# A change to a kernel

A Trainium2 kernel in Tile. Each change is traced through the code before it is run; then its result is given, and at the end why.

## The inputs

From the reference program:

~~~python
D_MODEL = 1024
BATCH = 1
SEQ = 512
DEPTH = 1
PLE_DIM = 256
SSM_WIDTH = D_MODEL // 2
SSM_GROUP = 16
SSM_GROUPS = SSM_WIDTH // SSM_GROUP
SSM_STATE = 64
POOL_WIDTH = D_MODEL // 2
POOL_WINDOWS = (2, 4, 8, 16)
POOL_GROUPS = len(POOL_WINDOWS)
POOL_GROUP_DIM = POOL_WIDTH // POOL_GROUPS
N_BRANCHES = 2
IN_PROJ_WIDTH = SSM_WIDTH + POOL_WIDTH + N_BRANCHES * D_MODEL
N_EXPERTS = 32
TOP_K = 4
D_EXPERT = D_MODEL
SWIGLU_LIMIT = 7.0
SWIGLU_ALPHA = 1.702
EXPERT_BLOCK = 128
LN_EPS = 1e-5
DEEPNORM_ALPHA = (2.0 * DEPTH) ** 0.25
DEEPNORM_BETA = (8.0 * DEPTH) ** -0.25
kernel_name = "hybrid_s5_pool_moe_deepnorm"
~~~

The reference program's inputs, by name, type and shape:

~~~text
x: float32 [1, 512, 1024]
p: float32 [1, 1, 512, 256]
w_in: float32 [1, 1024, 3072]
ssm_lambda_re: float32 [1, 32, 64]
ssm_lambda_im: float32 [1, 32, 64]
ssm_log_step: float32 [1, 32]
ssm_b_re: float32 [1, 32, 64, 16]
ssm_b_im: float32 [1, 32, 64, 16]
ssm_c_re: float32 [1, 32, 16, 64]
ssm_c_im: float32 [1, 32, 16, 64]
ssm_d: float32 [1, 32, 16]
w_glu_val: float32 [1, 512, 1024]
w_glu_gate: float32 [1, 512, 1024]
w_pool_group: float32 [1, 4, 128, 128]
pool_scale: float32 [1, 512]
w_pool_proj: float32 [1, 512, 1024]
w_out: float32 [1, 1024, 1024]
ln1_g: float32 [1, 1024]
ln1_b: float32 [1, 1024]
w_router: float32 [1, 1024, 32]
b_router: float32 [1, 32]
w_gate: float32 [1, 32, 1024, 1024]
b_gate: float32 [1, 32, 1024]
w_up: float32 [1, 32, 1024, 1024]
b_up: float32 [1, 32, 1024]
w_down: float32 [1, 32, 1024, 1024]
b_down: float32 [1, 32, 1024]
w_ple_gate: float32 [1, 1024, 1024]
w_ple_proj: float32 [1, 256, 1024]
ln2_g: float32 [1, 1024]
ln2_b: float32 [1, 1024]
~~~

## The kernel

This version passes the check below. Parts that the changes do not touch are left out, as marked.

~~~python
import math
from contextlib import ExitStack
import numpy as np
import concourse.bacc as _bacc
import concourse.bass as bass
import concourse.tile as tile
from concourse import mybir
from concourse.bass_utils import run_bass_kernel_spmd
from concourse.masks import make_identity
F32 = mybir.dt.float32
F32R = mybir.dt.float32r
BF16 = mybir.dt.bfloat16
I32 = mybir.dt.int32
U32 = mybir.dt.uint32
AF = mybir.ActivationFunctionType
OP = mybir.AluOpType
AX = mybir.AxisListType
PSUM = bass.MemoryType.PSUM
DRAM = bass.MemoryType.DRAM
T, D, E, K = 512, 1024, 32, 4
G, PS, H = 32, 64, 16
SW = 512
GP = G // 2
L, NCH = 4, 128
WINDOWS = (2, 4, 8, 16)
ALPHA = 2.0 ** 0.25
EPS = 1e-5
LIMIT = 7.0
SW_ALPHA = 1.702
# ... lines 30 to 36 stand in the diff
PMAT = (4, 6, 7, 9)
QVEC = (0, 4, 10, 15)
QTAB = (2, 4, 9, 14)
QMAT = (3, 8, 11, 17)
QOUT = (4, 9, 14, 18)
QST = (5, 10, 15, 18)
QY = (8, 13, 17, 23)
def _fl(v):
    return float(np.float32(v))
def layer(tc, x, xT, pT, ssm, ssm_d, log_step, w_in, w_val, w_glg, w_pg, pscale, w_pp, w_out,
          ln1_g, ln1_b, w_r, b_r, w_gate, b_gate, w_up, b_up, w_down, b_down, w_pleg, w_plep,
# ... lines 48 to 50 left out
    with top:
        _layer(top, tc, nc, x, xT, pT, ssm, ssm_d, log_step, w_in, w_val, w_glg, w_pg, pscale, w_pp,
               w_out, ln1_g, ln1_b, w_r, b_r, w_gate, b_gate, w_up, b_up, w_down, b_down, w_pleg,
               w_plep, ln2_g, ln2_b, out, dbg or {})
def _layer(top, tc, nc, x, xT, pT, ssm, ssm_d, log_step, w_in, w_val, w_glg, w_pg, pscale, w_pp,
           w_out, ln1_g, ln1_b, w_r, b_r, w_gate, b_gate, w_up, b_up, w_down, b_down, w_pleg,
           w_plep, ln2_g, ln2_b, out, dbg):
    V = nc.vector
    S = nc.scalar
    P = nc.gpsimd
    TE = nc.tensor
    keep = top.enter_context(tc.tile_pool(name="keep", bufs=1))
    dram = top.enter_context(tc.tile_pool(name="dram", bufs=1, space=DRAM))
    psum = top.enter_context(tc.tile_pool(name="psum", bufs=1, space=PSUM))
    def acc():
        return psum.tile([128, 512], F32, tag="acc", name="acc", bufs=4)
    def sacc():
        return psum.tile([128, 512], F32, tag="ss", name="ss", bufs=2)
    def tps():
        return psum.tile([128, 512], F32, tag="tp", name="tp", bufs=2)
    def bc(ap, parts):
        return bass.AP(tensor=ap.tensor, offset=ap.offset, ap=[[0, parts]] + [list(q) for q in ap.ap])
    fring = {"pool": None}
# ... lines 74 to 79 left out
    def split(v, h, l, lo_eng=None):
        S.copy(h, v)
        (lo_eng or V).tensor_tensor(l, v, h.bitcast(F32), op=OP.subtract)
    def wtile(src, k0, kb, c0, ncol, lo_eng=None):
        v = load_raw(src, k0, kb, c0, ncol)
        hl = []
        for t_ in ("hi", "lo"):
            hl.append(fring["pool"].tile([128, 1024], F32R, tag=t_, name=t_, bufs=fring[t_]).rearrange("p (k c) -> p k c", k=kb))
# ... lines 88 to 90 left out
        TE.matmul(o, lhsT=lh, rhs=rh, start=start, stop=False)
        TE.matmul(o, lhsT=lh, rhs=rl, start=False, stop=False)
        TE.matmul(o, lhsT=ll, rhs=rh, start=False, stop=stop)
    ident = keep.tile([128, 128], F32, name="ident")
    make_identity(nc, ident)
    hd = dram.tile([T, D], F32, name="hd")
    lst = dram.tile([T * E, 4], I32, name="lst")
    acc_d = dram.tile([T, D], F32, name="acc_d")
    tab = dram.tile([N_CAND, 1], I32, name="tab")
    fpool = tc.alloc_tile_pool(name="front", bufs=1, side="right", reuse_waits="tile")
    fring.update(pool=tc.alloc_tile_pool(name="fring", bufs=1, side="right", reuse_waits="tile"), raw=5, hi=4, lo=4)
    mix = tc.alloc_tile_pool(name="mix", bufs=1, side="right", reuse_waits="tile")
    pbr = tc.alloc_tile_pool(name="pbr", bufs=1, side="right", reuse_waits="tile")
    sp = tc.alloc_tile_pool(name="ssm", bufs=1, reuse_waits="tile")
    xa = [[fpool.tile([128, 4, 512], F32R, tag=t_, name=t_, bufs=2) for t_ in ("ahi", "alo")] for _ in range(2)]
    xh = lambda k: xa[k // 4][0][:, k % 4]
    xl = lambda k: xa[k // 4][1][:, k % 4]
    v_u = sp.tile([128, GP, 2, L, H], F32, tag="vz", name="v_u", bufs=1)
    pj = [acc() for _ in range(L)]
    for kk in range(4):
        c_ = slice(2 * (kk % 2), 2 * (kk % 2) + 2)
        if kk == 0:
            rx, rw = (fring["pool"].tile([128, 2, 512], F32, tag="raw", name="raw", bufs=fring["raw"]) for _ in range(2))
            w_ = [fring["pool"].tile([128, 2, 512], F32R, tag=t_, name=t_, bufs=fring[t_]) for t_ in ("hi", "lo")]
# ... lines 115 to 120 left out
        else:
            split(load_raw(xT, 2 * kk, 2, 0, 512), xa[kk // 2][0][:, c_], xa[kk // 2][1][:, c_])
            w_ = wtile(w_in, 2 * kk, 2, 0, 512)
# ... lines 124 to 145 left out
    def ts(o, i, a, op, b=None, op1=None):
        if b is None:
            V.tensor_scalar(o, i, a, None, op0=op)
        else:
            V.tensor_scalar(o, i, a, b, op0=op, op1=op1)
        return o
    def tt(o, a, b, op):
        V.tensor_tensor(o, a, b, op=op)
        return o
    def stt(o, a, s, b, op0, op1):
        V.scalar_tensor_tensor(o, a, s, b, op0=op0, op1=op1)
        return o
# ... lines 158 to 194 left out
    em, ea = new(), new()
# ... lines 196 to 242 left out
    def cmul(ore, oim, ar, ai, br_, bi_, u1, u2, E_=V):
        E_.tensor_tensor(u1, ar, br_, op=OP.mult)
        E_.tensor_tensor(u2, ai, bi_, op=OP.mult)
        E_.tensor_tensor(ore, u1, u2, op=OP.subtract)
        E_.tensor_tensor(u1, ar, bi_, op=OP.mult)
        E_.tensor_tensor(u2, ai, br_, op=OP.mult)
        E_.tensor_tensor(oim, u1, u2, op=OP.add)
    for a_, b_ in ((1, 1), (2, 1), (2, 2)):
        o_ = a_ + b_
# ... lines 252 to 273 left out
    EB = 16
    eb = sp.tile([128, 2, GP, EB], F32, name="eb")
# ... lines 276 to 294 left out
        pt = tps()
# ... lines 296 to 301 left out
        for n0 in m0:
# ... lines 303 to 318 left out
    P.iota(cnt, pattern=[[1, 16]], base=1, channel_multiplier=0, allow_small_or_imprecise_dtypes=True)
# ... lines 320 to 338 left out
    cpy = lambda e: {"P": P.tensor_copy, "S": S.copy, "V": V.tensor_copy}[e]
# ... lines 340 to 342 left out
    def q_vec(hs):
# ... lines 344 to 349 left out
        for ri in range(2):
            for g2 in range(2):
                q_ = slice(g2 * 64, (g2 + 1) * 64)
# ... lines 353 to 357 left out
        for g2 in range(2):
            q_ = slice(g2 * 64, (g2 + 1) * 64)
# ... lines 360 to 377 left out
    def q_mat(hs):
# ... lines 379 to 381 left out
        for ri in range(2):
            wt = sp.tile([128, HG, 128], F32, tag=f"wt{ri}", name=f"wt{ri}", bufs=1)
            pt = tps()
# ... lines 385 to 388 left out
        kp = tps()
# ... lines 390 to 394 left out
        kk_ = sp.tile([32, HG, L, H], F32, tag="kk", name="kk", bufs=1)
# ... lines 396 to 398 left out
    def q_out(hs):
# ... lines 400 to 404 left out
        for ri in range(2):
            for g2 in range(2):
                q_ = slice(g2 * 64, (g2 + 1) * 64)
                cpy(ENG[2])(qm[ri][q_, :, g2], cp[q_, ri, :, 1:5])
    def q_state(hs):
# ... lines 410 to 416 left out
        v4 = lambda o: o.rearrange("p (g c) -> p g c", g=4)
# ... lines 418 to 434 left out
        tt(hre[:, :, 1:], hre[:, :, 1:], zr[:, :, c1], OP.subtract)
        tt(him[:, :, 1:], him[:, :, 1:], zi[:, :, c1], OP.add)
        Q[hs].update(h=(hre, him))
    def q_y(hs):
        hre, him = Q[hs]["h"]
        y_ = sacc()
        for g in range(HG):
            o = y_[:, g * 128:(g + 1) * 128]
# ... lines 443 to 448 left out
        y_ = y_.rearrange("c (g j h) -> c g j h", g=8, j=L)
        CG = 2.0 * math.sqrt(2.0 / math.pi)
        S.activation(z4, y_, AF.Square)
        ts(z4, z4, _fl(CG * 0.044715), OP.mult, _fl(CG), OP.add)
        tt(z4, y_, z4, OP.mult)
        S.activation(z4, z4, AF.Sigmoid)
        tt(z4, y_, z4, OP.mult)
    bp = mix.tile([128, 8, 512], F32, tag="bp", name="bp", bufs=1)
    def ev_gate_b(m, o):
        S.activation(bp[:, m - 16], o, AF.Sigmoid)
    def ev_gate_a(m, o):
        S.activation(ga[:, m - 8], o, AF.Sigmoid)
    def ev_pp(m, o):
# ... lines 462 to 480 stand in the diff
        pu = pus[g]
        src = pu
        sh = 1
        for lv in range(g + 1):
            dst = wa[:, lv % 2]
            V.tensor_copy(dst[:, :sh], src[:, :sh])
            V.tensor_tensor(dst[:, sh:], src[:, sh:], src[:, :512 - sh], op=OP.add)
            src = dst
            sh *= 2
        w_ = WINDOWS[g]
        oth = wa[:, (g + 1) % 2]
        tt(oth[:, :w_], src[:, :w_], cnt[:, :w_], OP.mult)
        tt(pu[:, :w_], oth[:, :w_], pu[:, :w_], OP.subtract)
        stt(pu[:, w_:], src[:, w_:], 1.0 / w_, pu[:, w_:], OP.mult, OP.subtract)
        S.copy(ph[:, 0], pu)
        tt(ph[:, 1], pu, ph[:, 0].bitcast(F32), OP.subtract)
        return ph
    def pool_mat(g, ph):
        pu = pus[g]
        o = tps()
        mm3(o, wgh[:, g], wgl[:, g], ph[:, 0], ph[:, 1], start=True, stop=True)
        S.activation(pu, o, AF.Copy, scale=psc[:, g:g + 1])
        S.copy(mh[:, g], pu)
        tt(ml[:, g], pu, mh[:, g].bitcast(F32), OP.subtract)
    gb_g = chan_major(w_in, 2, [4, 5], xh, xl, ev_gate_b)
    pp_g = chan_major(w_pp, 1, [0, 1], lambda k: mh[:, k], lambda k: ml[:, k], ev_pp)
    ga_g = chan_major(w_in, 2, [2, 3], xh, xl, ev_gate_a)
    PV = {}
    side = {}
    def at(slot, f, *a):
        side.setdefault(slot, []).append((f, a))
# ... lines 512 to 519 left out
    for slot in range(24):
# ... lines 521 to 524 left out
        g_, n_ = ((up_g, 1) if slot < 4 else (gb_g, 1) if slot < 12 else (pp_g, 2) if slot < 16 else (ga_g, 1))
        for _ in range(n_):
# ... lines 527 to 531 left out
    for kk in range(4):
        pt = tps()
# ... lines 534 to 536 left out
        pv = pt.rearrange("p (i c) -> p i c", i=L)
# ... lines 538 to 541 left out
    late = tc.alloc_tile_pool(name="late", bufs=1, reuse_waits="tile")
# ... lines 543 to 545 left out
    for mp in range(4):
        wv = wtile(w_val, 0, 4, mp * 256, 256)
        wg_ = wtile(w_glg, 0, 4, mp * 256, 256)
        for m in range(2):
            c_ = slice(m * 128, (m + 1) * 128)
            ov_, og = acc(), acc()
            for w_, o in ((wg_, og), (wv, ov_)):
                for k in range(4):
                    mm3(o, w_[0][:, k, c_], w_[1][:, k, c_], zhf(k), zlf(k), start=k == 0, stop=k == 3)
            mm = 2 * mp + m
            mo = [q_[:, mm % 4] for q_ in mg[mm // 4]]
            sg = gap.tile([128, 512], F32, tag="sg", name="sg", bufs=2)
            S.activation(sg, og, AF.Sigmoid)
# ... lines 559 to 561 left out
            split(sg, mo[0], mo[1])
    gap.release()
    mix.release()
    mide = tc.alloc_tile_pool(name="mide", bufs=1, side="right", reuse_waits="tile")
    mid = tc.alloc_tile_pool(name="mid", bufs=1, side="right", reuse_waits="tile")
    late2 = tc.alloc_tile_pool(name="late2", bufs=1, reuse_waits="tile")
    if "merged" in dbg:
        dm = dbg["merged"].rearrange("(k p) t -> p k t", p=128)
        for n0 in range(2):
            for m in range(4):
                sg = mid.tile([128, 512], F32, tag="sg", name="sg", bufs=4)
                tt(sg, mg[n0][0][:, m].bitcast(F32), mg[n0][1][:, m].bitcast(F32), OP.add)
                nc.sync.dma_start(dm[:, n0 * 4 + m], sg)
        mid.release()
        mide.release()
        late2.release()
        late.release()
# ... lines 579 to 585 stand in the diff
    pth = mid.tile([128, 2, 512], F32R, name="pth")
    ptl = mid.tile([128, 2, 512], F32R, name="ptl")
    bdn = mid.tile([3 * E, D], F32R, name="bdn")
    wdt = mid.tile([3 * E, T], F32R, name="wdt")
    hTs = [[fpool.tile([128, 4, 512], F32R, tag=t_, name=t_, bufs=2) for t_ in ("ahi", "alo")] for _ in range(2)]
    def bcast_row(pool, src, n, **kw):
        t_ = pool.tile([128, n], F32, **kw)
        nc.sync.dma_start(t_, bc(src, 128))
        return t_
    g1 = bcast_row(mid, ln1_g, D, tag="lng", name="g1", bufs=1)
    b1 = bcast_row(mid, ln1_b, D, tag="lnb", name="b1", bufs=1)
    brt = bcast_row(mide, b_r, E, name="brt")
    wr = fring["pool"].tile([128, 1024], F32, tag="raw", name="raw", bufs=fring["raw"])[:, :8 * E].rearrange("p (k e) -> p k e", k=8)
    nc.sync.dma_start(wr, w_r.rearrange("(k p) e -> p k e", p=128))
    wr2 = mide.tile([128, 8, 2, E], F32R, name="wr2")
    split(wr, wr2[:, :, 0], wr2[:, :, 1])
    w3 = mide.tile([128, 4, 3, E], F32R, name="w3")
    bdr = fring["pool"].tile([128, 1024], F32, tag="raw", name="raw", bufs=fring["raw"])
    for r_ in range(3):
        nc.sync.dma_start(bdr[r_ * E:(r_ + 1) * E], b_down)
    S.copy(bdn, bdr[:3 * E])
    tt(bdn[2 * E:], bdr[2 * E:3 * E], bdn[2 * E:].bitcast(F32), OP.subtract)
    xgs = [late.tile([128, D], F32, name=f"xg{i}") for i in range(2)]
    for v_ in xgs:
        P.memset(v_, 0.0)
    def ln_stats(rs):
        n_ = len(rs)
        pool, m_, t_, bufs = (late, 2, "ln", 2) if n_ < 3 else (mlow, 4, "l4", 1)
        st, mv, wk, iv_ = (pool.tile([128, *sh], dt_, tag=t_ + x_, name=t_ + x_, bufs=bufs) for sh, dt_, x_ in
                           (((m_, 2, 6), F32, "st"), ((m_, 2), F32, "mv"), ((6, m_), F32, "wk"), ((2, m_), I32, "i")))
# ... lines 616 to 620 left out
        v_, u_ = wk[:, 0, :n_], wk[:, 1, :n_]
# ... lines 622 to 624 left out
        y_ = iv_[:, 1, :n_].bitcast(F32)
        for i in range(3):
# ... lines 627 to 630 left out
            y_ = z_
# ... lines 632 to 635 left out
    def layer_norm(r, g_, b_, o):
        _, mv, y_ = ln_stats([r])
# ... lines 638 to 640 left out
    P.iota(ie, pattern=[[1, E]], base=0, channel_multiplier=0, allow_small_or_imprecise_dtypes=True)
# ... lines 642 to 646 left out
    one = mide.tile([128, 128], BF16, name="one")
    P.memset(one, 1.0)
    P.affine_select(out=tri, in_=one, pattern=[[1, 128]], compare_op=OP.is_gt, fill=0.0, base=0,
                    channel_multiplier=-1)
    mkz = mide.tile([128, 7, E], BF16, name="mkz")
    P.memset(mkz, 0.0)
    mk = mkz[:, 3:]
# ... lines 654 to 662 left out
    def route_mm():
        po = tps()
        for k in range(8):
            parts = [(po[:2 * E], wr2[:, k].rearrange("p a e -> p (a e)"), 0), (po[:E], wr2[:, k, 0], 1)]
# ... lines 667 to 671 left out
    def route_vec():
        pt = tps()
        for t_ in range(4):
            TE.transpose(pt[:, t_ * 64:(t_ + 1) * 64], RT["lt"][:, t_ * 128:(t_ + 1) * 128], ident[:2 * E, :2 * E])
        pv = pt[:, :256].rearrange("p (t a e) -> p t a e", t=4, a=2)
# ... lines 677 to 681 left out
        for t_ in range(4):
# ... lines 683 to 712 left out
        V.tensor_reduce(rk, o2, axis=AX.X, op=OP.add)
        stt(ri, rk, float(E), ixf, OP.mult, OP.add)
        scat = []
        for t_ in range(4):
            for k in range(K):
                q_ = P.indirect_dma_start(out=lst, out_offset=bass.IndirectOffsetOnAxis(ap=ri[:, t_, k:k + 1], axis=0),
# ... lines 719 to 728 left out
    def route_w():
        pt = tps()
        for t_ in range(4):
            TE.transpose(pt[:3 * E, t_ * 128:(t_ + 1) * 128], RT["w3"][:, t_].rearrange("p r e -> p (r e)").bitcast(F32), ident)
        S.copy(wdt, pt[:3 * E])
    WO, POS = {}, {}
# ... lines 735 to 737 left out
    def wout_mm(n0, i, t_):
        c_ = slice(t_ * 128, (t_ + 1) * 128)
        po, w_ = POS[n0], WO[n0]
# ... lines 741 to 746 left out
    def wout_x(n0, t_):
        xt = mid.tile([128, 512], F32, tag="sg", name="xt", bufs=4)
# ... lines 749 to 755 left out
    def ln_T(t_):
        c_ = slice(t_ * 128, (t_ + 1) * 128)
        for q4 in range(2):
            pt = tps()
# ... lines 760 to 762 left out
            pv = pt.rearrange("p (k c) -> p k c", k=4)
            split(pv, hTs[q4][0][:, :, c_], hTs[q4][1][:, :, c_])
    PW = {}
    def ple_w(n0):
        PW[n0] = [wtile(w_pleg, 2 * i, 2, n0 * 512, 512, P if n0 == 0 and i in (1,) else None) for i in range(4)]
    def ple_g(n0, t_):
        c_ = slice(t_ * 128, (t_ + 1) * 128)
        w_ = PW[n0]
        o = acc()
        order = (2, 3, 4, 5, 0, 1, 6, 7)
        for kx in order:
            hh, hl_ = (q_[:, kx % 4, c_] for q_ in hTs[kx // 4])
# ... lines 775 to 786 left out
    def ple_p(n0, t_, o):
        wp = PW["p", n0]
        c_ = slice(t_ * 128, (t_ + 1) * 128)
# ... lines 790 to 799 left out
        TE.matmul(o, lhsT=wdt[:, t_ * 128:(t_ + 1) * 128], rhs=bdn[:, n0 * 512:(n0 + 1) * 512], start=True, stop=True)
# ... lines 801 to 808 left out
        for t_ in range(4):
            wout_mm(0, i, t_)
    for t_ in range(4):
        wout_x(0, t_)
    wout_w(1)
    for t_ in range(4):
# ... lines 815 to 829 left out
    def raw_tile(dt_=F32):
        pool, tag, bufs = ring[rn[0] % RAWS]
        rn[0] += 1
        return pool.tile([128, 2, D], dt_, tag=tag, name="eraw", bufs=bufs)
    ring = [(late, "eraw", 5)] * 5
    pre_raw = []
    for n in range(len(ring)):
        r = raw_tile()
        nc.sync.dma_start(r, (w_gate, w_up)[n // 4][0].rearrange("(p k) c -> p k c", k=8)[:, 2 * (n % 4):2 * (n % 4) + 2])
# ... lines 839 to 852 stand in the diff
                             bounds_check=T - 1, oob_is_err=False)
    ple_g(0, 3)
    cn = mide.tile([128, 4, 3, E], BF16, name="cn")
    for r_ in range(3):
        V.tensor_copy(cn[:, :, r_], mk)
    NC_ = N_CAND
    cps = tps()[:NC_, :2]
    ones2 = one[:, 0:2]
    for t_ in range(4):
        TE.matmul(cps, lhsT=cn[:, t_].rearrange("p r e -> p (r e)"), rhs=ones2, start=t_ == 0, stop=t_ == 3)
    bi = mide.tile([128, 4], F32, name="bi")
    for r_ in range(3):
        V.memset(bi[r_ * E:(r_ + 1) * E, 0:1], 128.0 * (r_ + 1))
    ov = mide.tile([128, 2], BF16, name="ov")
    V.tensor_scalar(ov[:NC_], cps, bi[:NC_, 0:1], None, op0=OP.is_gt)
# ... lines 868 to 873 stand in the diff
    V.tensor_copy(bx[:NC_, 0:1], bi[:NC_, 1:2])
    V.tensor_copy(bx[:1, 2:3], pps[:1, 256:257])
    P.iota(bx[:NC_, 1:2], pattern=[[0, 1]], base=E, channel_multiplier=1)
    ple_wp(0)
    for t_ in range(4):
        ple_p(0, t_, sacc())
# ... lines 880 to 883 left out
    og = [acc() for _ in range(4)]
    order = (0, 1, 2, 3)
    for i in order:
# ... lines 887 to 893 left out
        if i == order[3]:
            for t_ in range(4):
                ple_p(1, t_, (tps if t_ < 2 else sacc)())
        for t_ in range(4):
            c_ = slice(t_ * 128, (t_ + 1) * 128)
            w2 = PW[1][i]
            for k in range(2):
                kx = 2 * i + k
                hh, hl_ = (q_[:, kx % 4, c_] for q_ in hTs[kx // 4])
                st, sp_ = i == order[0] and k == 0, i == order[3] and k == 1
                TE.matmul(og[t_], lhsT=hh, rhs=w2[0][:, k], start=st, stop=False)
                TE.matmul(og[t_], lhsT=hh, rhs=w2[1][:, k], start=False, stop=False)
                TE.matmul(og[t_], lhsT=hl_, rhs=w2[0][:, k], start=False, stop=sp_)
            if i == order[3]:
                gl = mid.tile([128, 512], F32, tag="sg", name="gl", bufs=4)
                S.activation(gl, og[t_], AF.Sigmoid)
                PW[1, t_] = gl
    for t_ in range(4):
        ple_mul(1, t_)
        base_out(1, t_)
    if "base" in dbg:
        for t_ in range(4):
            nc.sync.dma_start(dbg["base"][t_ * 128:(t_ + 1) * 128], hq[t_])
        nc.sync.dma_start(dbg["ls"], ls.rearrange("p e w -> p (e w)").bitcast(F32))
        mid.release()
        mide.release()
        late2.release()
        late.release()
        fring["pool"].release()
        fpool.release()
        return
    mid.release()
# ... lines 926 to 969 stand in the diff
        return g_
    def g_sig(g_):
        s_ = mlow.tile([128, 512], F32, tag="s", name="s", bufs=2)
        S.activation(s_, g_, AF.Sigmoid, scale=_fl(SW_ALPHA))
        return s_
    def u_clip(pu_):
# ... lines 976 to 1047 stand in the diff
        io = raw_tile()
        tk = mlow.tile([128, 2], F32, tag="nm", name="tk", bufs=2)
        V.tensor_copy(tk[:, 0:1], ls[:, E - 1, 0:1])
        P.iota(io[:, 0, :T], pattern=[[1, T]], base=0, channel_multiplier=0, allow_small_or_imprecise_dtypes=True)
        ts(oh[:, 0, :T], io[:, 0, :T], tk[:, 0:1], OP.is_equal)
        return {"oh": oh[:, 0, :T]}
    def tail_load(fin):
        fin["r"] = []
        for i in range(2):
            r2_ = raw_tile()
            for j in range(2):
                t_ = 2 * i + j
                nc.sync.dma_start(r2_[:, j], acc_d[t_ * 128:(t_ + 1) * 128])
                fin["r"].append(r2_[:, j])
        return load_gb()
    def tail(fin, gb):
        e = E - 1
        po = {}
        def combine(t_):
            po[t_] = [f_() for f_ in ((acc, acc), (sacc, sacc), (tps, tps), (acc, acc))[t_]]
            for n0 in range(2):
                c_ = slice(n0 * 512, (n0 + 1) * 512)
                if t_ % 2 == 0:
                    TE.matmul(po[t_][n0], lhsT=ident, rhs=fin["r"][t_][:, c_], start=True, stop=False)
                for i in range(2):
                    TE.matmul(po[t_][n0], lhsT=fin["oh"][:, t_ * 128:(t_ + 1) * 128], rhs=yh[:, i, c_],
                              start=t_ % 2 == 1 and i == 0, stop=i == 1)
        y_ = y_tile()
        yh = raw_tile(F32R)
        for n0 in range(2):
            c_ = slice(n0 * 512, (n0 + 1) * 512)
            y_out(y_, PY[e][n0], n0, ls[:, e])
            split(y_[:, c_], yh[:, 0, c_], yh[:, 1, c_])
        for t_ in range(4):
            combine(t_)
        scatter(y_, ls[:, e])
# ... lines 1084 to 1090 left out
        nm, mv, y_ = ln_stats([lambda t_=t_: row(t_) for t_ in range(4)])
        def post(t_):
            v_ = [fin["r"][t_][:, n0 * 512:(n0 + 1) * 512] for n0 in range(2)]
            g_, b_ = ([gb[:, i, n0 * 512:(n0 + 1) * 512] for n0 in range(2)] for i in range(2))
            S.activation(v_[1], po[t_][1], AF.Identity, bias=nm[:, t_:t_ + 1], scale=y_[:, t_:t_ + 1])
            P.tensor_tensor(v_[1], v_[1], g_[1], op=OP.mult)
            stt(v_[0], po[t_][0], mv[:, t_, 0:1], g_[0], OP.subtract, OP.mult)
            stt(v_[0], v_[0], y_[:, t_:t_ + 1], b_[0], OP.mult, OP.add)
            put = lambda n0: nc.sync.dma_start(out[0, t_ * 128:(t_ + 1) * 128, n0 * 512:(n0 + 1) * 512], v_[n0])
            put(0)
            return lambda: (tt(v_[1], v_[1], b_[1], OP.add), put(1))
        last = post(0)
        for t_ in range(1, 4):
            nxt = post(t_)
# ... lines 1105 to 1118 stand in the diff
            nc.sync.dma_start(gb[:, i], bc(v, 128))
        return gb
    with tc.manual_schedule():
# ... lines 1122 to 1130 stand in the diff
        P.indirect_dma_start(out=tab, out_offset=bass.IndirectOffsetOnAxis(ap=bx[:NC_, 0:1], axis=0),
                             in_=bx[:NC_, 1:2], in_offset=None, bounds_check=NC_ - 1, oob_is_err=False)
        n = 0
        for e in range(E + 1):
# ... lines 1135 to 1149 stand in the diff
                if here:
                    _, m_, q_, _ = seq[n]
                    st_ = (PG, PU, PY)[m_]
# ... lines 1153 to 1162 stand in the diff
        rs = []
        for i in range(2):
            r2_ = raw_tile()
            for j in range(2):
                t_ = 2 * i + j
                nc.sync.dma_start(r2_[:, j], acc_d[t_ * 128:(t_ + 1) * 128])
                rs.append(r2_[:, j])
        for i in range(2):
            nm, mv, y_ = ln_stats(rs[2 * i:2 * i + 2])
            for j in range(2):
                t_ = 2 * i + j
                r_ = rs[t_]
                S.activation(r_, r_, AF.Identity, bias=nm[:, j:j + 1], scale=y_[:, j:j + 1])
                (P if j == 0 else V).tensor_tensor(r_, r_, gb[:, 0], op=OP.mult)
                V.tensor_tensor(r_, r_, gb[:, 1], op=OP.add)
                nc.sync.dma_start(out[0, t_ * 128:(t_ + 1) * 128], r_)
    nb_ = nc.values_load(bx[0:1, 2:3], min_val=0, max_val=N_CAND)
    with tc.For_i(0, nb_, 1) as it:
        te = mlow.tile([1, 1], I32, tag="te", name="te", bufs=1)
        nc.sync.dma_start(te, tab[bass.ds(it, 1), :])
        code = nc.values_load(te[0:1, 0:1], min_val=E, max_val=E + N_CAND - 1)
        ev, blk = code % E, code // E
        lt = mlow.tile([128, 4], I32, tag="lt", name="lt", bufs=1)
# ... lines 1186 to 1230 stand in the diff
    late.release()
_ORDER = ("x", "xT", "pT", "ssm", "ssm_d", "log_step", "w_in", "w_glu_val", "w_glu_gate", "w_pool_group",
          "pool_scale", "w_pool_proj", "w_out", "ln1_g", "ln1_b", "w_router", "b_router", "w_gate", "b_gate",
          "w_up", "b_up", "w_down", "b_down", "w_ple_gate", "w_ple_proj", "ln2_g", "ln2_b")
def _lay_out(inp):
    c = np.ascontiguousarray
    a = {k: np.asarray(v) for k, v in inp.items()}
    r = {}
    x = a["x"].reshape(T, D)
    r["x"], r["xT"] = c(x), c(x.T)
    r["pT"] = c(a["p"].reshape(T, -1).T)
    lam = [a[f"ssm_lambda_{s}"].reshape(GP, 2, PS).transpose(1, 2, 0).reshape(128, GP) for s in ("re", "im")]
    b = [a[f"ssm_b_{s}"].reshape(GP, 2, PS, H).transpose(1, 2, 0, 3).reshape(128, GP * H) for s in ("re", "im")]
    cc = [a[f"ssm_c_{s}"].reshape(GP, 2, H, PS).transpose(1, 3, 0, 2).reshape(128, GP * H) for s in ("re", "im")]
    r["ssm"] = c(np.concatenate(lam + b + cc, axis=1))
    r["ssm_d"] = c(a["ssm_d"].reshape(GP, 2, H).transpose(1, 2, 0).reshape(2 * H, GP))
    r["log_step"] = c(a["ssm_log_step"].reshape(G))
    r["pool_scale"] = c(a["pool_scale"].reshape(4, 128).T)
    for k in ("w_in", "w_glu_val", "w_glu_gate", "w_pool_group", "w_pool_proj", "w_out", "ln1_g", "ln1_b",
              "w_router", "b_router", "w_gate", "b_gate", "w_up", "b_up", "w_down", "b_down", "w_ple_gate",
# ... lines 1251 to 1253 left out
def kernel(**inputs):
# ... lines 1255 to 1258 left out
    out = nc.dram_tensor("out_0_dram", (1, T, D), F32, kind="ExternalOutput").ap()
# ... lines 1260 to 1263 left out
~~~

## The check

Each version is built for the chip and then run in the instruction-level simulator with its race detector on. The run must end, and the outputs must be finite and agree with the reference within bounds. A version can fail by a data race, a semaphore race, a deadlock, NaN or inf, wrong values, a read of memory that it has not written, or a refusal by the build. The simulator fills memory that was never written with NaN and refuses most reads of bytes that still belong to an earlier tile. Tile gives a tile its slot at its first write; tiles of one tag take their slots in the order in which the code first writes them, while other ready work may be reordered; a deadlock over slots is found when the kernel is built.

## Change 1, to the kernel above

~~~diff
--- before.py
+++ after.py
@@ -30,7 +30,8 @@
 OOB = 100000
 MAGIC = 1.5 * 2.0 ** 23
 N_CAND = 96
-RAWS = 11
+RAWS = 16
+NB = 4
 EBUF = 2
 ENG = 'SSSVP'
 PVEC = (4, 5, 7, 9)
@@ -462,19 +463,30 @@
         tt(bp[:, m], o, bp[:, m], OP.mult)
     st = {}
     def setup_late():
-        bgu = st["bgu"] = late.tile([4 * E, D], F32R, name="bgu")
-        sel = st["sel"] = late.tile([4 * E, 2, E], F32R, name="sel")
-        oner = st["oner"] = late.tile([1, 128], F32R, name="oner")
-        i4 = ident.rearrange("p (m a e) -> p m a e", m=2, a=2)
-        tt(sel, i4[:, :, 0], i4[:, :, 1], OP.add)
-        V.tensor_copy(oner, sel[0:1, 0, 0:1].bitcast(F32).to_broadcast([1, 128]))
-        brw = fring["pool"].tile([128, 1024], F32, tag="raw", name="raw", bufs=fring["raw"])
-        for i in range(4):
-            nc.sync.dma_start(brw[i * E:(i + 1) * E], (b_gate, b_up)[i // 2])
-        S.copy(bgu, brw)
-        for i in (1, 3):
-            q_ = slice(i * E, (i + 1) * E)
-            tt(bgu[q_], brw[q_], bgu[q_].bitcast(F32), OP.subtract)
+        btab = st["btab"] = late.tile([128, 2, 2, 256], F32R, name="btab")
+        sel = st["sel"] = late.tile([128, 16, NB], F32, name="sel")
+        one4 = st["one4"] = late.tile([1, NB, 128], F32R, name="one4")
+        jc = st["jc"] = late.tile([128, 1], F32, name="jc")
+        i2 = ident.rearrange("p (e j a) -> p e j a", e=16, a=2)
+        tt(sel, i2[:, :, :, 0], i2[:, :, :, 1], OP.add)
+        V.memset(one4.bitcast(F32), 0.0)
+        for j in range(NB):
+            V.tensor_copy(one4[:, j, j * 32:(j + 1) * 32], sel[0:1, 0, 0:1].to_broadcast([1, 32]))
+            V.memset(jc[j * 32:(j + 1) * 32], float(j))
+        odd = late.tile([128, 1], F32, name="odd")
+        V.tensor_reduce(odd, ident.rearrange("p (q a) -> p a q", a=2)[:, 1], axis=AX.X, op=OP.add)
+        ts(odd, odd, -1.0, OP.mult)
+        brw, bhi = (fring["pool"].tile([128, 1024], F32, tag="raw", name="raw", bufs=fring["raw"]) for _ in range(2))
+        v4 = brw.rearrange("r (m h c) -> r m h c", m=2, h=2)
+        for m_, b_ in enumerate((b_gate, b_up)):
+            for h_ in range(2):
+                for e_ in range(16):
+                    nc.sync.dma_start(v4[e_ * 8:(e_ + 1) * 8, m_, h_],
+                                      bass.AP(tensor=b_.tensor, offset=b_.offset + (h_ * 16 + e_) * D,
+                                              ap=[[256, NB], [0, 2], [1, 256]]))
+        bh_ = fring["pool"].tile([128, 1024], F32R, tag="hi", name="bhi", bufs=fring["hi"])
+        S.copy(bh_, brw)
+        stt(btab.rearrange("r m h c -> r (m h c)"), bh_.bitcast(F32), odd, brw, OP.mult, OP.add)
     def pool_vec(g):
         wa = pbr.tile([128, 2, 512], F32, tag="wa", name="wa", bufs=1)
         ph = pbr.tile([128, 2, 512], F32R, tag="ph", name="ph", bufs=1)
@@ -579,7 +591,7 @@
         fring["pool"].release()
         fpool.release()
         return
-    bgu, sel, oner = st["bgu"], st["sel"], st["oner"]
+    btab, sel, one4, jc = (st[k] for k in ("btab", "sel", "one4", "jc"))
     hq = [mid.tile([128, D], F32, name=f"h{t_}") for t_ in (3, 2, 1, 0)][::-1]
     for t_, n_, b_ in (("sg", 512, 4), ("lng", D, 1), ("lnb", D, 1)):
         mid.tile([128, n_], F32, tag=t_, name=t_, bufs=b_)
@@ -839,14 +851,20 @@
         pre_raw.append(r)
     ls = late.tile([128, E, 4], I32, name="ls")
     P.dma_start(ls.rearrange("p e w -> p (e w)"), lst[:128 * E].rearrange("(s e) w -> s (e w)", e=E))
-    def half_T(src, hl, q_):
+    ls4 = late.tile([128, NB, E, 4], I32, name="ls4")
+    for j in range(NB):
+        P.dma_start(ls4[j * 32:(j + 1) * 32].rearrange("s b e w -> s b (e w)"),
+                    lst[:128 * E].rearrange("(b s e) w -> s b (e w)", s=32, e=E))
+    ix4 = late.tile([128, NB, E], I32, name="ix4")
+    ts(ix4, ls4[:, :, :, 0], float(NB), OP.mult, jc, OP.add)
+    def half_T(src, o_, q_):
         pt = tps()
         for i in range(4):
             k = 4 * q_ + i
             TE.transpose(pt[:, i * 128:(i + 1) * 128], src[:, k * 128:(k + 1) * 128], ident)
-        split(pt.rearrange("p (k c) -> p k c", k=4), hl[0][:, 4 * q_:4 * q_ + 4], hl[1][:, 4 * q_:4 * q_ + 4])
-    def x_tiles():
-        return [px.tile([128, 8, 128], F32R, tag=t_, name=t_, bufs=2) for t_ in ("xh", "xl")]
+        S.copy(o_[:, 4 * q_:4 * q_ + 4], pt.rearrange("p (k c) -> p k c", k=4))
+    def x_tile():
+        return px.tile([128, 8, 128], F32, tag="xt", name="xt", bufs=2)
     def gather(xg, lst_):
         P.indirect_dma_start(out=xg, out_offset=None, in_=hd,
                              in_offset=bass.IndirectOffsetOnAxis(ap=lst_[:, 0:1], axis=0),
@@ -868,6 +886,10 @@
     pps = tps()
     TE.matmul(pps[:NC_, 0:2], lhsT=tri[:NC_, :NC_], rhs=ov[:NC_], start=True, stop=True)
     TE.matmul(pps[:1, 256:258], lhsT=one[:NC_, 0:1], rhs=ov[:NC_], start=True, stop=True)
+    for t_ in range(4):
+        TE.matmul(pps[:1, 320:320 + E], lhsT=one[:, 0:1], rhs=mk[:, t_], start=t_ == 0, stop=t_ == 3)
+    cnt_e = late.tile([1, E], I32, name="cnt_e")
+    V.tensor_copy(cnt_e, pps[:1, 320:320 + E])
     V.tensor_scalar(bi[:NC_, 1:2], ov[:NC_, 0:1], -1e6, 1e6, op0=OP.mult, op1=OP.add)
     tt(bi[:NC_, 1:2], pps[:NC_, 0:1], bi[:NC_, 1:2], OP.add)
     bx = late.tile([128, 4], I32, name="bx")
@@ -926,44 +948,74 @@
     mide.release()
     fring["pool"].release()
     fpool.release()
-    mtop, rg, rf, rd, rc, rb, ra, ea, mo, px, eb, mz, mlow = pools = [
+    mtop, rg, rf, rd, rc, rb, ra, re_, px, mz, mlow = pools = [
         tc.alloc_tile_pool(name=n_, bufs=1, side="right", reuse_waits="tile")
-        for n_ in ("mtop", "rg", "rf", "rd", "rc", "rb", "ra", "ea", "mo", "px", "eb", "mz", "mlow")]
-    ring += [(p_, "eraw", 1) for p_ in (ra, rb, rd, rg, rc, rf)]
-    for p_, sh, dt_, tag, bufs in ((mtop, [128, 2, D], F32R, "elo", 3),
-                                   (mo, [128, 8, 128], F32R, "hl", 1), (mz, [128, 8, 128], F32R, "hh", 1),
-                                   (mz, [128, 512], F32, "g", 2), (mz, [128, D], F32, "y", 1), (mz, [128, D], F32, "u2", 1),
+        for n_ in ("mtop", "rg", "rf", "rd", "rc", "rb", "ra", "re", "px", "mz", "mlow")]
+    ring += [(p_, "eraw", 1) for p_ in (ra, rb, rd, rg, rc, rf, re_)] + [(mtop, "eraw", 4)] * 4
+    for p_, sh, dt_, tag, bufs in ((mz, [128, NB, 2, 128], F32, "ht", 2),
+                                   (mz, [128, 128], F32R, "sel", 2), (mz, [128, 512], F32, "g", 2), (mz, [128, D], F32, "y", 2), (mz, [128, D], F32, "u2", 2),
                                    (mlow, [128, 512], F32, "s", 2),
                                    (mlow, [128, 512], F32, "u", 2), (mlow, [128, 2], F32, "nm", 2),
-                                   (mlow, [128, 4], I32, "lt", 1), (mlow, [1, 1], I32, "te", 1),
-                                   (mtop, [128, 2, D], F32R, "ehi", 1)):
+                                   (mlow, [128, 4], I32, "lt", 1), (mlow, [128, NB, 4], I32, "lt4", 1),
+                                   (mlow, [128, NB], I32, "lx4", 1), (mlow, [1, 1], I32, "te", 1)):
         p_.tile(sh, dt_, tag=tag, name=tag, bufs=bufs)
-    hn, hpools = [0], [ea, eb, mtop]
-    def hi_tile(sh=(128, 2, D)):
-        pool = hpools[hn[0] % len(hpools)]
-        hn[0] += 1
-        return pool.tile([*sh], F32R, tag="ehi", name="ehi", bufs=1)
-    def split_tile(r, parts=False):
-        hi = hi_tile()
-        lo = mtop.tile([128, 2, D], F32R, tag="elo", name="elo", bufs=3)
-        if parts:
-            for i in range(2):
-                split(r[:, i], hi[:, i], lo[:, i])
-        else:
-            split(r, hi, lo)
-        return hi, lo
-    def mm_tile(os, a, w_, q_, last, half=False):
-        for kk, n0 in [(i % 2, i // 2) if half else (i // 2, i % 2) for i in range(4)]:
-            k = 2 * q_ + kk
-            c_ = slice(n0 * 512, (n0 + 1) * 512)
-            TE.matmul(os[n0], lhsT=a[0][:, k], rhs=w_[0][:, kk, c_], start=k == 0, stop=False)
-            TE.matmul(os[n0], lhsT=a[0][:, k], rhs=w_[1][:, kk, c_], start=False, stop=False)
-            TE.matmul(os[n0], lhsT=a[1][:, k], rhs=w_[0][:, kk, c_], start=False, stop=last and k == 7)
-    def h_tiles():
-        return [p_.tile([128, 8, 128], F32R, tag=t_, name=t_, bufs=1) for p_, t_ in ((mz, "hh"), (mo, "hl"))]
+    def mm_blk(os, xt, w_, q_, b, first):
+        for kk in range(2):
+            for j in range(4):
+                x_ = xt[:, 2 * q_ + kk, b * 32:(b + 1) * 32] if first is None else xt[:, b, kk, q_ * 32:(q_ + 1) * 32]
+                TE.matmul(os[b // 2][j * 32:(j + 1) * 32, b % 2 * 256:b % 2 * 256 + 256], lhsT=x_,
+                          rhs=w_[:, kk, j * 256:(j + 1) * 256], start=first is True and b % 2 == 0 and kk == 0,
+                          stop=q_ == 3 and kk == 1, skip_group_check=True)
+    def mm_tile(os, xt, w_, q_, down, pre=None, n_=None):
+        first = q_ == 0 if down else None
+        for g_ in range(2):
+            def body(bs):
+                for b in bs:
+                    mm_blk(os, xt, w_, q_, b, first)
+            if g_ == 0 or n_ is None:
+                if pre and q_ == 0:
+                    pre(os[g_])
+                body((2 * g_, 2 * g_ + 1))
+            else:
+                with tc.If(n_ > 64):
+                    if pre and q_ == 0:
+                        pre(os[1])
+                    body((2,))
+                    with tc.If(n_ > 96):
+                        body((3,))
+    def mm_rows(os, ht, w_, q_):
+        for n0 in range(2):
+            for kk in range(2):
+                TE.matmul(os[n0], lhsT=ht[:, 2 * q_ + kk], rhs=w_[:, kk, n0 * 512:(n0 + 1) * 512],
+                          start=q_ == 0 and kk == 0, stop=q_ == 3 and kk == 1)
+    def h_tile():
+        return mz.tile([128, NB, 2, 128], F32, tag="ht", name="ht", bufs=2)
+    def h_T(u2, ht, g_):
+        pt = tps()
+        for i in range(4):
+            TE.transpose(pt[:, i * 128:(i + 1) * 128], u2[:, (4 * g_ + i) * 128:(4 * g_ + i + 1) * 128], ident)
+        S.copy(ht[:, 2 * g_:2 * g_ + 2], pt.rearrange("p (b u c) -> p b u c", b=2, u=2))
+    def h_T_rows(u2, ht, g_):
+        pt = tps()
+        for i in range(4):
+            TE.transpose(pt[:, i * 128:(i + 1) * 128], u2[:, (4 * g_ + i) * 128:(4 * g_ + i + 1) * 128], ident)
+        for i in range(2):
+            b = 2 * g_ + i
+            S.copy(ht.rearrange("p (j u) c -> p u j c", u=2)[:, :, :, b * 32:(b + 1) * 32],
+                   pt[:, i * 256:(i + 1) * 256].rearrange("p (u j s) -> p u j s", u=2, j=4))
     def scatter(y_, lst_):
         P.indirect_dma_start(out=acc_d, out_offset=bass.IndirectOffsetOnAxis(ap=lst_[:, 0:1], axis=0), in_=y_,
                              in_offset=None, bounds_check=T - 1, oob_is_err=False, compute_op=OP.add)
+    def scatter4(y_, ix_):
+        prev = []
+        for b in range(NB):
+            q_ = P.indirect_dma_start(out=acc_d.rearrange("t (j c) -> (t j) c", j=4),
+                                      out_offset=bass.IndirectOffsetOnAxis(ap=ix_[b], axis=0),
+                                      in_=y_[:, b * 256:(b + 1) * 256], in_offset=None, bounds_check=4 * T - 1,
+                                      oob_is_err=False, compute_op=OP.add)
+            for o_ in prev:
+                tc.declare_no_dep(q_.ins, o_.ins, reason="the slots of an expert are tokens of their own")
+            prev.append(q_)
     def g_min(pg):
         g_ = mz.tile([128, 512], F32, tag="g", name="g", bufs=2)
         ts(g_, pg, LIMIT, OP.min)
@@ -976,72 +1028,72 @@
         u_ = mlow.tile([128, 512], F32, tag="u", name="u", bufs=2)
         ts(u_, pu_, LIMIT, OP.min, -LIMIT, OP.max)
         return u_
-    def h_mul(u2, g_, s_, n0):
-        pv = u2.rearrange("t (k p) -> t p k", k=8)[:, n0 * 64:(n0 + 1) * 64]
-        P.tensor_tensor(pv, g_.rearrange("t (p k) -> t p k", k=8), s_.rearrange("t (p k) -> t p k", k=8), op=OP.mult)
+    def glu(u2, n0, u_, g_):
+        stt(u2[:, n0 * 512:(n0 + 1) * 512], u_, 1.0, g_, OP.add, OP.mult)
     def u2_tile():
-        return mz.tile([128, D], F32, tag="u2", name="u2", bufs=1)
+        return mz.tile([128, D], F32, tag="u2", name="u2", bufs=2)
     def y_out(y_, py, n0, lst_):
         S.activation(y_[:, n0 * 512:(n0 + 1) * 512], py, AF.Copy, scale=lst_[:, 2:3].bitcast(F32))
+    def y_out4(y_, py, b, w_):
+        c_ = slice(b % 2 * 256, b % 2 * 256 + 256)
+        S.activation(y_[:, b * 256:(b + 1) * 256], py[b // 2][:, c_], AF.Copy, scale=w_.bitcast(F32))
     def y_tile():
-        return mz.tile([128, D], F32, tag="y", name="y", bufs=1)
-    def bias_e(o, m_, n0, e):
-        TE.matmul(o, lhsT=sel[:, m_, e:e + 1].to_broadcast([4 * E, 128]), rhs=bgu[:, n0 * 512:(n0 + 1) * 512],
-                  start=False, stop=True)
-    def raw_load(src, q_):
+        return mz.tile([128, D], F32, tag="y", name="y", bufs=2)
+    def sel_e(e):
+        t_ = mz.tile([128, 128], F32R, tag="sel", name="sel_e", bufs=2)
+        V.tensor_copy(t_.rearrange("p (j s) -> p j s", j=NB), sel[:, e % 16, :, None].to_broadcast([128, NB, 32]))
+        return t_
+    def bias_e(m_, e):
+        def f(o):
+            TE.matmul(o, lhsT=SL[e],
+                      rhs=btab[:, m_, e // 16, None, :].to_broadcast([128, 2, 256]), start=True, stop=False,
+                      skip_group_check=True)
+        return f
+    def raw_load(src, q_, down):
         r = raw_tile()
-        nc.sync.dma_start(r, src.rearrange("(p k) c -> p k c", k=8)[:, 2 * q_:2 * q_ + 2])
+        v = src.rearrange("(k p) c -> p k c", p=128) if down else src.rearrange("(p k) c -> p k c", k=8)
+        nc.sync.dma_start(r, v[:, 2 * q_:2 * q_ + 2])
         return r
     seq = []
     for e in range(E + 1):
         for m_ in range(3):
             if (m_ < 2 and e < E) or (m_ == 2 and e > 0):
                 seq += [(e, m_, q_, (w_gate, w_up)[m_][e] if m_ < 2 else w_down[e - 1]) for q_ in range(4)]
-    raws, split_, OH, X, HT, GS, SS, US, U2, PG, PU, PY, YT = ({} for _ in range(13))
+    raws, X, HT, GS, SS, U2, PG, PU, PY, YT, CN, SL = ({} for _ in range(12))
     for n, r in enumerate(pre_raw):
         raws[n] = r
     NR = RAWS
     def do_load(n):
         if n < len(seq) and n not in raws:
-            raws[n] = raw_load(seq[n][3], seq[n][2])
-    def do_split(n):
-        if n < len(seq):
-            split_[n] = split_tile(raws.pop(n), n >= len(seq) - 2)
-            do_load(n + NR)
+            raws[n] = raw_load(seq[n][3], seq[n][2], seq[n][1] == 2)
     def hooks(e, s):
         if s in (0, 1) and e >= 2:
             if s == 0:
                 YT[e - 2] = y_tile()
-            y_out(YT[e - 2], PY[e - 2][s], s, ls[:, e - 2])
+            for b in (2 * s, 2 * s + 1):
+                y_out4(YT[e - 2], PY[e - 2], b, ls4[:, b, e - 2, 2:3])
         if s == 2 and e >= 2:
-            scatter(YT.pop(e - 2), ls[:, e - 2])
-        if 1 <= e < E:
-            p = e - 1
-            if s == 0:
-                stt(GS[p][1], US[p][1], 1.0, GS[p][1], OP.add, OP.mult)
-                U2[p] = u2_tile()
-                for n0 in range(2):
-                    h_mul(U2[p], GS[p][n0], SS[p][n0], n0)
-            if s in (3, 4):
-                if s == 3:
-                    HT[p] = h_tiles()
-                half_T(U2[p], HT[p], s - 3)
+            scatter4(YT.pop(e - 2), [ix4[:, b, e - 2:e - 1] for b in range(NB)])
+        if 1 <= e and s in (1, 2):
+            if s == 1:
+                HT[e - 1] = h_tile() if e < E else x_tile()
+            (h_T if e < E else h_T_rows)(U2[e - 1], HT[e - 1], s - 1)
         if e < E:
-            if s in (5, 6):
-                GS.setdefault(e, []).append(g_min(PG[e][s - 5]))
+            if s in (4, 5):
+                GS.setdefault(e, []).append(g_min(PG[e][s - 4]))
+                SS.setdefault(e, []).append(g_sig(GS[e][s - 4]))
             if s in (6, 7):
-                SS.setdefault(e, []).append(g_sig(GS[e][s - 6]))
-                if e == E - 1:
-                    P.tensor_tensor(GS[e][s - 6], GS[e][s - 6], SS[e][s - 6], op=OP.mult)
-            if s in (8, 9) and e < E - 1:
-                US.setdefault(e, []).append(u_clip(PU[e][s - 8]))
-            if s == 11 and e < E - 1:
-                stt(GS[e][0], US[e][0], 1.0, GS[e][0], OP.add, OP.mult)
+                tt(GS[e][s - 6], GS[e][s - 6], SS[e][s - 6], OP.mult)
+            if s in (8, 9):
+                if s == 8:
+                    U2[e] = u2_tile()
+                glu(U2[e], s - 8, u_clip(PU[e][s - 8]), GS[e][s - 8])
             if s == 1 and e + 1 < E:
+                SL[e + 1] = sel_e(e + 1)
                 gather(xgs[(e + 1) % 2], ls[:, e + 1])
             if s in (7, 9) and e + 1 < E:
                 if s == 7:
-                    X[e + 1] = x_tiles()
+                    X[e + 1] = x_tile()
                 half_T(xgs[(e + 1) % 2], X[e + 1], (s - 7) // 2)
     def tail_prep():
         oh = raw_tile(F32R)
@@ -1105,14 +1157,6 @@
             last()
             last = nxt
         last()
-    def last_glu(e):
-        U2[e] = u2_tile()
-        kp = lambda v: v.rearrange("t (p k) -> t p k", k=8)
-        for n0 in range(2):
-            US.setdefault(e, []).append(u_clip(PU[e][n0]))
-        for n0 in range(2):
-            stt(U2[e].rearrange("t (k p) -> t p k", k=8)[:, n0 * 64:(n0 + 1) * 64], kp(US[e][n0]), 1.0, kp(GS[e][n0]),
-                OP.add, OP.mult)
     def load_gb():
         gb = raw_tile()
         for i, v in enumerate((ln2_g, ln2_b)):
@@ -1122,9 +1166,8 @@
         for n in range(NR):
             do_load(n)
         gather(xgs[0], ls[:, 0])
-        X[0] = x_tiles()
-        for i in range(2):
-            do_split(i)
+        X[0] = x_tile()
+        SL[0] = sel_e(0)
         for i in range(2):
             half_T(xgs[0], X[0], i)
         P.iota(bx[:NC_, 1:2], pattern=[[0, 1]], base=E, channel_multiplier=1)
@@ -1135,15 +1178,9 @@
             for s in range(12):
                 if e == E - 1 and s == 9:
                     fin = tail_prep()
-                if e == E - 1 and s == 8:
-                    last_glu(e)
-                if e == E - 1 and s == 10:
-                    HT[e] = x_tiles()
-                    for q_ in range(2):
-                        half_T(U2[e], HT[e], q_)
+                if e < E and s == 0:
+                    CN[e] = TE.value_load(cnt_e[0:1, e:e + 1])
                 here = n < len(seq) and seq[n][0] == e and 4 * seq[n][1] + seq[n][2] == s
-                if here:
-                    do_split(n + 2)
                 hooks(e, s)
                 if e == E and s == 2:
                     gb = tail_load(fin)
@@ -1153,10 +1190,12 @@
                     k_ = e if m_ < 2 else e - 1
                     if q_ == 0:
                         st_[k_] = [acc(), acc()] if m_ < 2 or k_ == E - 1 else [sacc(), sacc()]
-                    mm_tile(st_[k_], X[e] if m_ < 2 else HT[k_], split_.pop(n), q_, m_ == 2, n == len(seq) - 1)
-                    if q_ == 3 and m_ < 2:
-                        for n0 in range(2):
-                            bias_e(st_[k_][n0], m_, n0, e)
+                    w_ = raws.pop(n)
+                    if m_ == 2 and k_ == E - 1:
+                        mm_rows(st_[k_], HT[k_], w_, q_)
+                    else:
+                        mm_tile(st_[k_], X[e] if m_ < 2 else HT[k_], w_, q_, m_ == 2, bias_e(m_, e) if m_ < 2 else None, CN[k_])
+                    do_load(n + NR)
                     n += 1
         tail(fin, gb)
     def finish(gb):
@@ -1186,45 +1225,52 @@
         nc.sync.dma_start(lt, lst.rearrange("(b s e) w -> b s e w", s=128, e=E)[bass.ds(blk, 1), :, bass.ds(ev, 1), :]
                           .rearrange("b s e w -> s (b e w)"))
         wv = [w_.rearrange("e k c -> (e k) c")[bass.ds(ev * D, D), :] for w_ in (w_gate, w_up, w_down)]
-        br0 = rg.tile([1, 2 * D], F32, tag="eraw", name="br0", bufs=1)
+        lt4 = mlow.tile([128, NB, 4], I32, tag="lt4", name="lt4", bufs=1)
+        for j in range(NB):
+            nc.sync.dma_start(lt4[j * 32:(j + 1) * 32],
+                              lst.rearrange("(k b s e) w -> k b s e w", b=NB, s=32, e=E)[bass.ds(blk, 1), :, :, bass.ds(ev, 1), :]
+                              .rearrange("k b s e w -> s (k b) (e w)"))
+        lx4 = mlow.tile([128, NB], I32, tag="lx4", name="lx4", bufs=1)
+        ts(lx4, lt4[:, :, 0], float(NB), OP.mult, jc, OP.add)
+        br0 = raw_tile()[0:1].rearrange("p m c -> p (m c)")
         nc.sync.dma_start(br0[:, :D], b_gate[bass.ds(ev, 1), :])
         nc.sync.dma_start(br0[:, D:], b_up[bass.ds(ev, 1), :])
-        bh = hpools.pop(1).tile([1, 2 * D], F32R, tag="ehi", name="bh", bufs=1)
-        bl = mtop.tile([1, 2 * D], F32R, tag="elo", name="bl", bufs=3)
+        bh, bl = (raw_tile(F32R)[0:1].rearrange("p m c -> p (m c)") for _ in range(2))
         split(br0, bh, bl)
-        def bias(o, c0):
-            TE.matmul(o, lhsT=oner, rhs=bh[:, c0:c0 + 512], start=False, stop=False)
-            TE.matmul(o, lhsT=oner, rhs=bl[:, c0:c0 + 512], start=False, stop=True)
-        xg = raw_tile()[:, 0]
+        def bias(m_):
+            def f(o):
+                for j in range(NB):
+                    for i, v in enumerate((bh, bl)):
+                        TE.matmul(o, lhsT=one4[:, j],
+                                  rhs=v[:, None, m_ * D + j * 256:m_ * D + (j + 1) * 256].to_broadcast([1, 2, 256]),
+                                  start=j == 0 and i == 0, stop=False, skip_group_check=True)
+            return f
+        xg = xgs[0]
         P.memset(xg, 0.0)
         gather(xg, lt)
-        xt_, ht_ = x_tiles(), h_tiles()
+        xt_, ht_ = x_tile(), h_tile()
         for q_ in range(2):
             half_T(xg, xt_, q_)
         pp = []
         for m_ in range(2):
             os = [acc(), acc()]
             for q_ in range(4):
-                mm_tile(os, xt_, split_tile(raw_load(wv[m_], q_)), q_, False)
-            for n0 in range(2):
-                bias(os[n0], m_ * D + n0 * 512)
+                mm_tile(os, xt_, raw_load(wv[m_], q_, False), q_, False, bias(m_))
             pp.append(os)
         u2 = u2_tile()
         for n0 in range(2):
             g_ = g_min(pp[0][n0])
-            s_ = g_sig(g_)
-            u_ = u_clip(pp[1][n0])
-            stt(g_, u_, 1.0, g_, OP.add, OP.mult)
-            h_mul(u2, g_, s_, n0)
-        for q_ in range(2):
-            half_T(u2, ht_, q_)
+            tt(g_, g_, g_sig(g_), OP.mult)
+            glu(u2, n0, u_clip(pp[1][n0]), g_)
+        for g_ in range(2):
+            h_T(u2, ht_, g_)
         os = [sacc(), sacc()]
         for q_ in range(4):
-            mm_tile(os, ht_, split_tile(raw_load(wv[2], q_)), q_, True)
+            mm_tile(os, ht_, raw_load(wv[2], q_, True), q_, True)
         y_ = y_tile()
-        for n0 in range(2):
-            y_out(y_, os[n0], n0, lt)
-        scatter(y_, lt)
+        for b in range(NB):
+            y_out4(y_, os, b, lt4[:, b, 2:3])
+        scatter4(y_, [lx4[:, b:b + 1] for b in range(NB)])
         finish(load_gb())
     for p_ in pools[::-1] + [late2]:
         p_.release()
~~~

### Trace

1. The hunks, in order.
- Constants: `RAWS` 11 to 16, `NB = 4`.
- `setup_late`: new `btab`, `sel`, `one4`, `jc`, `odd` in `late`; 64 bias DMAs into `brw`.
- Unpacking of `st` renamed.
- `ls4`, `ix4` added; `half_T` writes one F32 tile of tag `xt`.
- `cnt_e` summed in `pps[:1, 320:352]`.
- Pools and ring rebuilt; `mm_blk`, `mm_tile` with two nested `tc.If`, `mm_rows`, `h_T`, `h_T_rows`, `scatter4`.
- `glu`, `y_out4`, `sel_e`, `bias_e`, `raw_load(down)`, new `hooks` slots.
- `last_glu` and `do_split` removed; `CN[e]` loaded on TensorE at s = 0; `do_load(n + NR)` moved behind the matmuls.
- Overflow loop: `lt4`, `lx4`, `bias(m_)`, `mm_tile` without `n_`.

2. Ring count. `late` gives 5 entries, seven pools give one each, `mtop` gives 4: 16, equal to `RAWS`. Load n + 16 takes the slot of tile n and is written after `mm_tile` has read tile n, so no slot cycle forms.

3. Space. Right side before, in KiB per partition: raw 48, elo 24, ehi 24, hl and hh 8, g 4, y 4, u2 4, xh and xl 16, s and u 8, total 140. After: raw 88, ht 8, sel 1, g 4, y 8, u2 8, xt 8, s and u 8, total 133. `late` grows by about 4 KiB (`one4` +1.5, `ls4` 2, `ix4` 0.5). The peak of the earlier phases cannot be formed, since those allocations are left out.

4. Bias table. Partition r = e·8 + j·2 + a receives `b[h·16+e, j·256:(j+1)·256]`, repeated over a by the source step of 0; the Trainium skill, "DMA: Bandwidth & Descriptors", allows a source to repeat. All of `brw` is covered: 16 × 8 partitions, 4 × 256 columns. `odd` is −1 on odd partitions, so `btab = bh_·odd + brw` holds the value on even rows and the remainder on odd rows. `sel[p, e, j]` is 1 for p = 8e + 2j and 8e + 2j + 1. `bias_e` therefore gives output partition 32j + s the bias of column block j, for both 256-column halves. This matches `rhs=w_[:, kk, j * 256:(j + 1) * 256]`. `bhi` from the `raw` tag is never written and takes no slot.

5. Are the counts disturbed? `start=t_ == 0` at column 320 clears the bank's bits on quadrant 0, not its data. Columns 0:2 and 256:258 are complete single matmuls, so the later reads `pps[:NC_, 0:1]` and `pps[:1, 256:257]` are intact. `cnt_e` is written before any `TE.value_load`.

6. Layouts. Gate output: `os[b // 2]`, partition 32j + s, column (b % 2)·256 + c holds slot 32b + s, hidden unit 256j + c. `h_T` transposes chunk 4g + i, that is b = 2g + i // 2, u = i % 2, giving `ht[p, b, u, 32j + s]` for hidden unit 256j + 128u + p. The down matmul reads `xt[:, b, kk, q_ * 32:...]` against row (2q + kk)·128 + p under `"(k p) c"`: equal for j = q, u = kk. `h_T_rows` places k = 2j + u, and `mm_rows` reads `ht[:, 2 * q_ + kk]`. `ix4 = 4·token + j` addresses `(t j)` rows of 256. The indices agree.

7. Accumulation flags. Gate and up: the full-bank bias matmul has `start=True`, and all blocks follow with `first is True` false. Down: block 0 at q = 0, kk = 0 starts each quadrant j; block 1 finds cleared bits in columns 256:512 and overwrites. The Trainium skill, "PSUM — Partial Sum Buffer", names this idiom as valid for disjoint columns. Blocks 2 and 3 repeat it in `os[1]`.

8. Who writes `os[1]`? For `g_ == 1` with `n_` given, every write stands under `with tc.If(n_ > 64):`, both `pre(os[1])` and `body((2,))`; `body((3,))` stands under `n_ > 96`. The main loop always passes `CN[k_]`. Routing gives 512 × 4 = 2048 assignments over 32 experts, a mean of exactly 64. Not all 32 counts can exceed 64, as the sum would then be at least 2080. So at least one expert has a count of 64 or less on any input.

9. Who reads `os[1]`? `hooks` at s = 5 runs `g_min(PG[e][s - 4])`, that is `ts(g_, pg, LIMIT, OP.min)` over the whole `PG[e][1]`, with no condition. At s = 9 `u_clip(PU[e][s - 8])` reads `PU[e][1]`. For an expert with count at most 64 all four `tc.If` blocks of the gate matrix are skipped, and `PG[e][1]` receives no write. Its `acc` slot, one of four banks, holds an earlier tile: an `og` or `ple_g` tile at e = 0, an earlier expert's gate or up tile later. This applies to e = 31 as well, since only its down matrix goes through `mm_rows`. The read meets bytes of another tile.

10. The down stage has a wider gap. With a count from 65 to 96, `PY[k][1]` gets block 2 in columns 0:256 only; no bias matmul fills the bank. `y_out4(..., b, ...)` at s = 1 of expert k + 2 reads `py[1][:, 256:512]` for b = 3 regardless. If expert 0 has at most 64 tokens, the fault comes at e = 0, s = 5. If experts 0 and 1 both lie in 65 to 96, it comes at e = 2, s = 1 from the `ss` slot. The `bounds_check` of `scatter4` could drop such rows later, but the read has happened by then.

11. Other new operands. Matmul outputs start at partitions 0, 32, 64, 96; the Trainium skill, "TensorE: Matmul & The Clock Gate", lists these four positions, and also notes a hardware bug on quadrant 3 of the XBUS selection table, without stating a refusal. On plain fp32 under column tiling, on `V.memset(one4.bitcast(F32), 0.0)` feeding an F32R matmul, and on `tc.If` over a TensorE-only value inside `manual_schedule`, the Trainium skill does not say. These remain open as possible refusals.

12. Ordering. `scatter4` drops edges only among the four scatters of one expert. Slots 32b + s of one expert name different tokens, so their rows in `acc_d` are disjoint; edges between experts stay. In the overflow loop `n_` is None, both banks are fully written, and `xgs[0]` is zeroed before the gather. The removed `split_tile` takes with it only the waits on `ehi` and `elo`; the matmuls now depend on the raw DMA directly.

13. Weighing. Layouts, flags and ring close. A refusal by the build would come first, but it rests on builder behaviour that no printed line decides. The unconditional read of a conditionally written bank, steps 8 to 10, follows from the printed lines and the count 2048 / 32, and occurs on every schedule. The expected first failure is the read of `PG[e][1]` in `g_min`, or of `PY[k][1]` in `y_out4`, while the bank still holds an earlier tile.

Verdict before the run: it reads memory that it has not written, or goes out of bounds (chance of passing: 6 in 100).

### Result

The version read memory that it had not written, or went out of bounds.

~~~text
RuntimeError: Attempt to read data for psum tensor acc_3472 (id: 134) accessed memory that's potentially conflicting with
  - acc_3199 (line 67, 
~~~

## Trying a fix

Steps 8 to 10 found it: `acc_3472` is likely a gate or up bank skipped by `n_ > 64`, still holding `acc_3199`; line 67 is likely `acc`'s, and the message is cut there. Gate and up need an unconditional bias, and the down bank both starting blocks.

~~~diff
--- before.py
+++ after.py
@@ -973,12 +973,12 @@
                 for b in bs:
                     mm_blk(os, xt, w_, q_, b, first)
-            if g_ == 0 or n_ is None:
+            if g_ == 0 or n_ is None or (down and q_ == 0):
                 if pre and q_ == 0:
                     pre(os[g_])
                 body((2 * g_, 2 * g_ + 1))
             else:
+                if pre and q_ == 0:
+                    pre(os[1])
                 with tc.If(n_ > 64):
-                    if pre and q_ == 0:
-                        pre(os[1])
                     body((2,))
                     with tc.If(n_ > 96):
~~~

Every `os[1]` now has all 512 columns written before any branch: by the bias for gate and up, by blocks 2 and 3 at `q_ == 0` for down. Skipped rows hold finite values that `bounds_check` should drop. No tile is added. The remaining risks are groups whose last `stop` lies in a skipped branch, and races or value errors that the first fault hid; these are moderate. Chance of passing: 70 in 100.

The patched version passed the check.

The pass confirms that the checked run reads no bank unwritten; the patched version was not run on a chip. It cures the fault and gives up part of the skipping: at `q_ == 0` the down matmuls of blocks 2 and 3, and for gate and up the bias matmul of `os[1]`, run for every expert that goes through `mm_tile`. That `bounds_check` drops the unused rows rests on left-out lines. The patch is one hunk with two alterations, and neither was tested alone.

## Why change 1 failed

The check's stated rule decides the case: most reads of bytes that still belong to an earlier tile are refused, and the read in the message was. A tile taken afresh for each expert therefore needs its own write over every byte read, on the skipped branch too. The old `mm_tile` wrote both banks unconditionally, which protected these reads.

On a chip the leftovers of the failing version stay with the unused slots, since the down operand `xt[:, b, kk, q_ * 32:(q_ + 1) * 32]` feeds only block b and `mm_rows` keeps one row per slot; harm depends on `bounds_check` and, in the last expert's `combine`, on `oh` dropping them, and their `lst` indices come from left-out lines (not run).

The trace in hindsight. Steps 8 and 9 decided it. The message names two `acc` tiles, so the fault met first was likely in a gate or up bank rather than in step 10's `ss` bank; the patched version covers both. The result bears on step 11: the kernel built and ran, so none of the new operands or `tc.If` blocks was refused. Step 3's earlier peak, step 9's previous slot owner at e = 0 and step 12's distinct tokens rested on left-out lines.

To carry over. When a change moves writes of a tile under `tc.If`, list every reader of that tile, follow the skipped branch, and check that on every path that reaches a reader the writes of the same tile cover each byte read. In an unrolled Python loop, a tile allocated afresh per trip needs those writes on every trip that reads it, for any read that the simulator checks.
